# Two multi-branch attention layers, a gated-recurrence layer and a mixture of experts

A Trainium2 kernel in Tile, and a series of changes to it. Each change is traced through the code, then its result is given.

The kernel keeps 256 tokens of width 1024 in `X` and runs `layer1` for two layers, then a layer that joins a gated recurrence to neighbourhood attention, then 16 experts with 32 tokens each. Projection weights come through `load_raw` into five `wr` slots, and `W` splits each that it loads into a high and a low part that `mm` multiplies in three matmuls. The generators from `mod_group` are advanced by `step` inside `W`, so that modulation vectors are computed between projections. Many working buffers are views that `Carve` cuts from the five `big` tiles, first by `LAYOUT1` and then by `LAYOUT2`, and matmul results go through eight PSUM banks in the pools `pmm`, `psc` and `ptp`. The framework derives all semaphores from the accesses in code order, so the order of the Python lines decides which write a read sees.

## The inputs

The reference program's inputs, by name, type and shape:

~~~text
x: float32 [1, 256, 1024]
c: float32 [1, 1024]
w_ada: float32 [2, 1024, 3072]
b_ada: float32 [2, 3072]
g_pre: float32 [2, 1024]
g_post: float32 [2, 1024]
w_in: float32 [2, 1024, 7328]
g_q: float32 [2, 256]
w_uq: float32 [2, 256, 768]
g_kv: float32 [2, 128]
w_ukv: float32 [2, 128, 1024]
sink: float32 [2, 8]
lam_q1: float32 [2, 64]
lam_k1: float32 [2, 64]
lam_q2: float32 [2, 64]
lam_k2: float32 [2, 64]
g_sub: float32 [2, 128]
w_o_mla: float32 [2, 512, 1024]
w_o_swa: float32 [2, 512, 1024]
w_o_diff: float32 [2, 512, 1024]
w_out: float32 [2, 1024, 1024]
rel_bias: float32 [32, 12]
c_2: float32 [1, 1024]
ctx_2: float32 [1, 256, 1024]
c_ctx_2: float32 [1024]
w_mod_2: float32 [1, 1024, 6144]
b_mod_2: float32 [1, 6144]
g_pre1_2: float32 [1, 1024]
g_post1_2: float32 [1, 1024]
g_pre2_2: float32 [1, 1024]
g_post2_2: float32 [1, 1024]
w_in_2: float32 [1, 1024, 4096]
w_out_2: float32 [1, 1024, 1024]
na_rpb_2: float32 [1, 8, 15, 31]
hg_lb_logits_2: float32 [2, 512]
hg_norm_2: float32 [1, 128]
w_router_2: float32 [1, 1024, 16]
w_gate_2: float32 [1, 16, 1024, 2752]
w_up_2: float32 [1, 16, 1024, 2752]
w_down_2: float32 [1, 16, 2752, 1024]
~~~

## The kernel

This version passes the check below. Parts that the changes do not touch are left out, as marked.

~~~python
import math
from contextlib import ExitStack
import numpy as np
import concourse.bass as bass
import concourse.tile as tile
from concourse import mybir
from concourse._compat import with_exitstack
F32 = mybir.dt.float32
F32R = mybir.dt.float32r
U32 = mybir.dt.uint32
AF = mybir.ActivationFunctionType
ALU = mybir.AluOpType
AX = mybir.AxisListType
PSUM = bass.MemoryType.PSUM
P = 128
S = 256
D = 1024
KC = D // P
EPS = 1e-6
NEG = -1e30
HID = 2752
E = 16
CAP = 32
SL = 704
RAW = 1024
NRAW = 5
NSPL = 3
POOL_EVERY = 2
NL = 5
NW2 = 5
NW3 = 4
STAGE = None
def _fm(w, c0, n):
    return w[:, c0:c0 + n].reshape(-1, P, n).transpose(1, 0, 2).reshape(P, -1)
def _tm(w, k0, k1, c0, n):
    return w[k0 * P:k1 * P, c0:c0 + n].reshape(k1 - k0, P, n).transpose(1, 0, 2).reshape(P, -1)
def _tiles1(l, w_ada, w_in, w_uq, w_ukv, w_o, w_out):
    out = []
    def add(key, n, fn):
        out.append(((l,) + key, n, fn))
# ... lines 41 to 45 left out
    def uq(k):
        w = w_uq[l]
        r = w.reshape(256, 8, 96)[:, :, 64:96].reshape(256, 8, 2, 16)[:, :, ::-1].reshape(256, 256)
        return np.concatenate([w, r], axis=1)[k * P:(k + 1) * P]
# ... lines 50 to 55 left out
                def mk(i=i):
                    w = w_in[l][:, c0:c0 + 512].reshape(D, 2, 4, 64).transpose(0, 2, 1, 3).reshape(D, 512)
                    return _fm(w, i * P, P)
            else:
                def mk(i=i):
                    return _fm(w_in[l], c0 + i * P, P)
            add((name, i), 1024, mk)
    def tm(name, c0):
        for h in range(4):
            add((name, h), 1024, lambda h=h: _tm(w_in[l], 2 * h, 2 * h + 2, c0, 512))
    fm("za", 416, 4)
    fm("qb", 928, 4, True)
    fm("kvb", 1440, 2)
    fm("zb", 1696, 4)
# ... lines 70 to 82 left out
FM2 = (("qn", 0), ("kn", 512), ("qh", 1536), ("zf", 2048), ("zb", 2560))
TM2 = (("vn", 1024), ("ih", 3072), ("gh", 3584))
def _tiles2(w_mod, w_in, w_out, w_router):
    out = []
    def add(key, n, fn):
        out.append((("m",) + key, n, fn))
# ... lines 89 to 111 left out
def _offsets():
    off, o = {}, 0
    for key, n, _ in _all_tiles():
        off[key] = (o, n)
        o += n * P
    return off, o
def _pack_weights(a):
    off, tot = _offsets()
    flat = np.empty(tot, np.float32)
    for key, n, fn in _all_tiles(a):
        o, _ = off[key]
        flat[o:o + n * P] = np.ascontiguousarray(fn()).reshape(-1)
    return flat
WD_MAIN = 10 * 4 * 512
WD_ROW = WD_MAIN + 1536
# ... lines 127 to 141 left out
COLS = (("c", 8), ("c2", 8), ("cctx", 8), ("b_ada", 48), ("g_pre", 16), ("g_post", 16), ("g_q", 4), ("g_kv", 2),
        ("g_sub", 2), ("b_mod", 48), ("g_pre1", 8), ("g_post1", 8), ("g_pre2", 8), ("g_post2", 8), ("hgn", 1),
        ("lb", 8))
def _col_offsets():
    off, o = {}, 0
    for n, w in COLS:
        off[n] = (o, o + w)
        o += w
    return off, o
def _pack_cols(a):
    src = dict(c=a["c"], c2=a["c_2"], cctx=a["c_ctx_2"], b_ada=a["b_ada"], g_pre=a["g_pre"], g_post=a["g_post"],
               g_q=a["g_q"], g_kv=a["g_kv"], g_sub=a["g_sub"], b_mod=a["b_mod_2"], g_pre1=a["g_pre1_2"],
               g_post1=a["g_post1_2"], g_pre2=a["g_pre2_2"], g_post2=a["g_post2_2"], hgn=a["hg_norm_2"],
               lb=a["hg_lb_logits_2"])
    return np.ascontiguousarray(np.concatenate([np.asarray(src[n]).reshape(-1, P).T for n, _ in COLS], axis=1))
def _pack_rows(a):
    return np.ascontiguousarray(np.concatenate([np.asarray(a[n]).reshape(-1) for n in
                                                ("sink", "lam_q1", "lam_k1", "lam_q2", "lam_k2")])[None, :])
def _t5_bucket(rel):
    bounds = (1, 2, 3, 4, 5, 6, 7, 8, 12, 16, 23, 32, 46, 64, 91)
    n = np.abs(rel)
    return np.where(rel > 0, 16, 0) + np.searchsorted(np.array(bounds), n, side="right")
CST = (("ident", 128), ("tokid", 2))
# ... lines 165 to 167 left out
CSTS = (CST, CST1, CST2, CST3)
def _cst_offsets(cst=CST):
    off, o = {}, 0
    for n, w in cst:
        off[n] = (o, o + w)
        o += w
    return off, o
# ... lines 175 to 218 left out
    def __init__(self, hi, lo):
        self.hi, self.lo = hi, lo
    def __getitem__(self, i):
        return Op(self.hi[i], self.lo[i])
    def r(self, pat, **kw):
        return Op(self.hi.rearrange(pat, **kw), self.lo.rearrange(pat, **kw))
# ... lines 225 to 230 left out
)
LAYOUT2 = (
    (("f0", 512), ("f1", 512), ("qh", 512), ("kk0", 512), ("kk0", 512)),
    (("sp0", 1024), ("sp1", 1024), ("kpT0", 512)),
    (("kk1", 512), ("kk1", 512), ("qd0", 512), ("qd0", 512), ("d1s0", 512)),
    (("qd1", 512), ("qd1", 512), ("d1s1", 512), ("kp0", 512), ("kp1", 512)),
    (("ihx", 1024), ("am0", 512), ("am1", 512), ("kpT1", 512)),
)
class Carve:
    def __init__(self, big, pool, layout):
        self.big, self.pool, self.places, self.turn = big, pool, {}, {}
        for c, row in enumerate(layout):
            o = 0
            for tag, n in row:
                self.places.setdefault(tag, []).append((c, o, n))
                o += n
            assert o <= HID
    def tile(self, shape, dt, name=None, tag=None, bufs=None):
        if tag not in self.places:
            return self.pool.tile(shape, dt, name=name, tag=tag, bufs=bufs)
        k = self.turn.get(tag, 0)
        self.turn[tag] = k + 1
        c, o, n = self.places[tag][k % len(self.places[tag])]
        size = math.prod(shape[1:])
        assert size <= n and shape[0] == P
        v = self.big[c][:, o:o + size]
        if dt != F32:
            v = v.bitcast(dt)
        if len(shape) == 2:
            return v
        d = "abcd"[:len(shape) - 1]
        return v.rearrange("p (%s) -> p %s" % (" ".join(d), " ".join(d)), **dict(zip(d, shape[1:])))
@with_exitstack
def tile_kernel(ctx, tc, x_d, ctx_d, wf_d, wg_d, wu_d, wd_d, cols_d, rows_d, relb_d, rpb_d, cst_d, cst1_d, cst2_d, cst3_d, out_d):
    nc = tc.nc
    OFF, _ = _offsets()
    CO, ncol = _col_offsets()
    KO = {}
    for g in CSTS:
        KO.update(_cst_offsets(g)[0])
    persist = ctx.enter_context(tc.tile_pool(name="persist", bufs=1))
    small = ctx.enter_context(tc.tile_pool(name="small", bufs=4))
    mw1 = ctx.enter_context(tc.tile_pool(name="mw1", bufs=NL))
    t1 = ctx.enter_context(ExitStack())
    right = t1.enter_context(ExitStack())
    wr = right.enter_context(tc.tile_pool(name="wr", bufs=NRAW, side="right"))
    ws = right.enter_context(tc.tile_pool(name="ws", bufs=NSPL, side="right"))
    mid = right.enter_context(tc.tile_pool(name="mid", bufs=1, side="right"))
    left = t1.enter_context(ExitStack())
    wA = left.enter_context(tc.tile_pool(name="wA", bufs=1))
    pmm = ctx.enter_context(tc.tile_pool(name="pmm", bufs=3, space=PSUM))
    psc = ctx.enter_context(tc.tile_pool(name="psc", bufs=3, space=PSUM))
    ptp = ctx.enter_context(tc.tile_pool(name="ptp", bufs=2, space=PSUM))
    cols = persist.tile([P, ncol], F32, name="cols")
    nc.sync.dma_start(cols, cols_d)
    X = persist.tile([P, 2, D], F32, name="X")
    cst = persist.tile([P, P + 2], F32, name="cst")
    nc.sync.dma_start(cst, cst_d)
    ident = cst[:, 0:P]
    big = [mw1.tile([P, HID], F32, name="big%d" % i, tag="mw") for i in range(NL)]
    w1 = Carve(big, wA, LAYOUT1)
    cst1 = w1.tile([P, 640], F32, name="cst1", tag="cst1")
    def K(t, n):
        return t[:, KO[n][0]:KO[n][1]]
    def col(n, a=0, b=None):
        o0, o1 = CO[n]
        return cols[:, o0 + a:(o1 if b is None else o0 + b)]
    mhalf = persist.tile([P, 16], F32, name="mhalf")
    nc.vector.memset(mhalf, -0.5)
    ones = persist.tile([P, 1], F32, name="ones")
    nc.vector.memset(ones, 1.0)
    cnt = {"n": 0}
    def uid(s):
        cnt["n"] += 1
        return "%s_%d" % (s, cnt["n"])
    def st(n, nm="s", dt=F32, p=P):
        return small.tile([p, n], dt, name=uid(nm), tag="%s%d" % (nm, n))
    def dump(src):
        nc.sync.dma_start(out_d.rearrange("o (t p) d -> p (o t) d", p=P), src)
    def mm(ps, a, b, start, stop):
        nc.tensor.matmul(ps, a.hi, b.hi, start=start, stop=False)
        nc.tensor.matmul(ps, a.hi, b.lo, start=False, stop=False)
        nc.tensor.matmul(ps, a.lo, b.hi, start=False, stop=stop)
    def f32mm(ps, a, b, start=True, stop=True):
        nc.tensor.matmul(ps, a, b, start=start, stop=stop)
    def rstd(ss, n, scale=1.0, nm="rs"):
        w = ss.shape[1]
        v = st(w, nm)
        nc.vector.tensor_scalar(v, ss, scale / n, EPS, ALU.mult, ALU.add)
        nc.gpsimd.tensor_tensor(v, v, mhalf[:ss.shape[0], :w], ALU.pow)
        return v
    def ps_of(pool, tag):
        def f():
            return pool.tile([P, 512], F32, name=uid(tag), tag=tag)
        return f
    ps_mm, ps_sc, ps_tp = ps_of(pmm, "mm"), ps_of(psc, "sc"), ps_of(ptp, "tp")
    def load_raw(key):
        o, n = OFF[key]
        t = wr.tile([P, RAW], F32, name=uid("w"), tag="w")
        nc.sync.dma_start(t[:, :n], bass.AP(wf_d.tensor, wf_d.offset + o, [[n, P], [1, n]]))
        return t[:, :n]
    def split_to(dst, src):
        nc.scalar.copy(dst.hi, src)
        nc.vector.tensor_tensor(dst.lo, src, dst.hi.bitcast(F32), ALU.subtract)
    later = []
    def step():
        if later:
            if next(later[0], None) is None:
                later.pop(0)
                step()
    def W(key):
        cnt["w"] = cnt.get("w", 0) + 1
        if cnt["w"] % 2:
            step()
        t = load_raw(key)
        n = t.shape[1]
        hi = ws.tile([P, RAW], F32R, name=uid("wh"), tag="wh")[:, :n]
        lo = ws.tile([P, RAW], F32R, name=uid("wl"), tag="wl")[:, :n]
        nc.scalar.copy(hi, t)
        eng = nc.gpsimd if POOL_EVERY and cnt["w"] % POOL_EVERY == 0 else nc.vector
        eng.tensor_tensor(lo, t, hi.bitcast(F32), ALU.subtract)
        return Op(hi, lo)
    def fm_alloc(pool, tag, n, bufs=2):
        out = []
        for i in range(n // 4):
            hi = pool.tile([P, 4, S], F32R, name=uid(tag), tag=tag + "h", bufs=bufs)
            lo = pool.tile([P, 4, S], F32R, name=uid(tag), tag=tag + "l", bufs=bufs)
            out += [Op(hi[:, j], lo[:, j]) for j in range(4)]
        return out
    def silu_cols(src, n):
        th = st(n, "sc")
        nc.scalar.activation(th, src, AF.Tanh, scale=0.5)
        nc.vector.tensor_scalar(th, th, 1.0, 0.5, ALU.add, ALU.mult)
        r = persist.tile([P, n], F32, name=uid("silc"))
        nc.vector.tensor_tensor(r, th, src, ALU.mult)
        return r
# ... lines 367 to 369 left out
    def mod_group(keys, jobs):
        accs = [w1.tile([P, D], F32, name=uid("macc"), tag="macc", bufs=2) for _ in jobs]
        for k, key in enumerate(keys):
            yield True
            w = load_raw(key)
            for (c, _, _), acc in zip(jobs, accs):
                if k == 0:
                    nc.vector.tensor_scalar(acc, w, c[:, 0:1], None, ALU.mult)
                else:
                    nc.vector.scalar_tensor_tensor(acc, w, c[:, k:k + 1], acc, ALU.mult, ALU.add)
        for (_, out, bias), acc in zip(jobs, accs):
            tp = ps_tp()
            for i in range(8):
                f32mm(tp[:, i:i + 1], acc[:, i * P:(i + 1) * P], ones)
            nc.vector.tensor_tensor(out, tp[:, 0:8], bias, ALU.add)
    def bcast_row(src, dst):
        for hf in range(2):
            tp = ps_tp()
            for i in range(4):
                f32mm(tp[:, i * P:(i + 1) * P], src[:, 4 * hf + i:4 * hf + i + 1].to_broadcast([P, P]), ident)
            nc.vector.tensor_copy(dst[:, hf * 512:(hf + 1) * 512], tp)
    modv = [persist.tile([P, 24], F32, name="mod%d" % l) for l in range(2)]
    m2 = persist.tile([P, 48], F32, name="m2")
    mc = persist.tile([P, 16], F32, name="mc")
    def mods1(l, q):
        return mod_group([(l, "ada", q, k) for k in range(8)],
                  [(cact, modv[l][:, 8 * q:8 * q + 8], col("b_ada", 24 * l + 8 * q, 24 * l + 8 * q + 8))])
    def mods2(q):
        jobs = [(cact2, m2[:, 8 * q:8 * q + 8], col("b_mod", 8 * q, 8 * q + 8))]
        if q < 2:
            jobs.append((cactc, mc[:, 8 * q:8 * q + 8], col("b_mod", 8 * q, 8 * q + 8)))
        return mod_group([("m", "mod", q, k) for k in range(8)], jobs)
    def normalise(src, xn):
        ss = st(2, "ss")
        nc.scalar.activation(xn[:, 0], src[:, 0], AF.Square, accum_out=ss[:, 0:1])
        nc.vector.tensor_tensor_reduce(xn[:, 1], src[:, 1], src[:, 1], 1.0, 0.0, ALU.mult, ALU.add, accum_out=ss[:, 1:2])
        r = rstd(ss, D)
        nc.vector.tensor_scalar(xn[:, 0], src[:, 0], r[:, 0:1], None, ALU.mult)
        nc.scalar.mul(xn[:, 1], src[:, 1], r[:, 1:2])
    def transposed(xn, a, b, dst, pool):
        for i in range(0, KC, 2):
            tp = ps_tp()
            for j in range(2):
                for t in range(2):
                    nc.tensor.transpose(tp[:, j * S + t * P:j * S + (t + 1) * P], xn[:, t, (i + j) * P:(i + j + 1) * P],
                                        ident)
            for j in range(2):
                k = i + j
                s = tp[:, j * S:(j + 1) * S]
                f = pool.tile([P, S], F32, name=uid("h32"), tag="h32", bufs=2)
                nc.scalar.activation(dst[k].hi, s, AF.Identity, bias=b[:, k:k + 1], scale=a[:, k:k + 1])
                nc.vector.tensor_scalar(f, s, a[:, k:k + 1], b[:, k:k + 1], ALU.mult, ALU.add)
                nc.vector.tensor_tensor(dst[k].lo, f, dst[k].hi.bitcast(F32), ALU.subtract)
    def fm_proj(keys, hT, emit):
        for i in range(0, len(keys), 2):
            o = ps_mm()
            for j in range(2):
                w = W(keys[i + j]).r("p (k c) -> p k c", k=KC)
                for k in range(KC):
                    mm(o[:, j * S:(j + 1) * S], w[:, k], hT[k], k == 0, k == KC - 1)
            emit(i // 2, o.rearrange("p (j s) -> p j s", j=2))
# ... lines 431 to 440 left out
    def ks(name, n, pre):
        return [pre + (name, i) for i in range(n)]
    def silu2(dst, ps):
        nc.scalar.activation(dst, ps, AF.Tanh, scale=0.5)
        nc.vector.scalar_tensor_tensor(dst, dst, 1.0, ps, ALU.add, ALU.mult)
    def finish():
        while later:
            step()
    nc.sync.dma_start(X, x_d.rearrange("o (t p) d -> p (o t) d", p=P))
    xn0 = wA.tile([P, 2, D], F32, name="xn0", tag="xn")
# ... lines 451 to 454 left out
    trow = nc.dram_tensor("rel_rows", [12, 512], F32, kind="Internal").ap()
    def rel_rows():
        relb = w1.tile([P, 12], F32, name="relb", tag="relb")
# ... lines 458 to 460 left out
        onehot = w1.tile([P, 512], F32, name="onehot", tag="og")
        nc.sync.dma_start(onehot, cst1_d[:, 640:1152])
        tps = ps_tp()
        f32mm(tps[:12], relb[:33], onehot[:33])
        tsb = w1.tile([P, 512], F32, name="tsb", tag="rp")
        nc.vector.tensor_copy(tsb[:12], tps[:12])
        nc.sync.dma_start(trow, tsb[:12])
    def rel_tile(h):
        t = w1.tile([P, 384], F32, name=uid("rel"), tag="rel", bufs=2)
        nc.sync.dma_start(t, bass.AP(trow.tensor, trow.offset + h * 512, [[1, P], [1, 384]]))
        return t
    sink = persist.tile([P, 16], F32, name="sink")
    lam = persist.tile([P, 2], F32, name="lam")
    lam_init = [0.8 - 0.6 * math.exp(-0.3 * l) for l in range(2)]
    def lambdas():
        nc.sync.dma_start(sink, rows_d[:, 0:16].to_broadcast([P, 16]))
        rows = w1.tile([P, 512], F32, name="rows", tag="og")
# ... lines 478 to 490 left out
    def back(a):
        d = [list(x) for x in a.ap]
        return bass.AP(a.tensor, a.offset + (d[-1][1] - 1) * d[-1][0], d[:-1] + [[-d[-1][0], d[-1][1]]])
    def tiles_back(a):
        return back(a.rearrange("p j (t q) -> p (j t) q", t=2))
    def softmax_rows(sc, bias, sinkcol, half):
        mx = st(2, "mx")
        if bias is not None:
            for t in range(2):
                nc.vector.tensor_tensor_reduce(sc[:, t], sc[:, t], bias[:, (1 - t) * P:(1 - t) * P + S], 1.0, -3e38,
                                               ALU.add, ALU.max, accum_out=mx[:, t:t + 1])
        else:
# ... lines 503 to 509 left out
        p = w1.tile([P, 2, S], F32, name=uid("p"), tag="p", bufs=3)
        for t in range(2):
            nc.scalar.activation(p[:, t], sc[:, t], AF.Exp, bias=nm[:, t:t + 1], accum_out=sm[:, t:t + 1])
        if sinkcol is not None:
            es = st(2, "es")
            nc.scalar.activation(es, nm, AF.Exp, bias=sinkcol)
            nc.vector.tensor_tensor(sm, sm, es, ALU.add)
        r = st(2, "r")
# ... lines 518 to 521 left out
    def transpose_p(p, rev):
        tp = ps_tp()
        for kt in range(2):
            for t in range(2):
                nc.tensor.transpose(tp[:, kt * S + t * P:kt * S + (t + 1) * P], p[:, t, kt * P:(kt + 1) * P], ident)
        PT = w1.tile([P, 2, S], F32, name=uid("PT"), tag="PT", bufs=2)
# ... lines 528 to 530 left out
    def layer1(l, xn, after_tok, before_out):
        L = (l,)
        md = modv[l]
        A = st(8, "modA")
        nc.vector.scalar_tensor_tensor(A, md[:, 8:16], 1.0, col("g_pre", 8 * l, 8 * l + 8), ALU.add, ALU.mult)
        B = md[:, 0:8]
        if xn is None:
            xn = w1.tile([P, 2, D], F32, name=uid("xn"), tag="xn")
# ... lines 539 to 541 left out
        cqT = w1.tile([P, 2, S], F32, name=uid("cqT"), tag="cqT")
        ckvT = w1.tile([P, S], F32, name=uid("ckvT"), tag="ckvT")
        ps_kr = ps_sc()
        def on_tok(t, ps):
            ss = st(2, "ss")
            u = w1.tile([P, 416], F32, name=uid("tok"), tag="tok", bufs=2)
# ... lines 548 to 559 left out
            nc.scalar.mul(u[:, 256:384], ps[:, 256:384], r[:, 1:2])
            tp = ps_tp()
            for i in range(3):
                nc.tensor.transpose(tp[:, i * P:(i + 1) * P], u[:, i * P:(i + 1) * P], ident)
# ... lines 564 to 570 left out
        def gate_fm(name):
            z = w1.tile([P, 4, S], F32, name=uid("z"), tag="z", bufs=2)
            def on(i, ps):
                silu2(z[:, 2 * i:2 * i + 2], ps)
            fm_proj(ks(name, 4, L), hT, on)
            return z
        za = gate_fm("za")
        qm = w1.tile([P, 8, S], F32, name=uid("qm"), tag="qm")[:96]
        km = w1.tile([P, 8, S], F32, name=uid("km"), tag="km")[:96]
        vm = w1.tile([P, 2, 512], F32, name=uid("vm"), tag="v", bufs=2)
# ... lines 581 to 586 left out
        for g in range(4):
# ... lines 588 to 597 left out
            tmp = w1.tile([P, 2, S], F32, name=uid("rp"), tag="rp")[:96]
# ... lines 599 to 613 left out
        def attend(pair, qk, bias, sinkcols, v_of, z, oT):
# ... lines 615 to 629 left out
            f = w1.tile([P, S], F32, name=uid("o32"), tag="o32", bufs=2)
# ... lines 631 to 636 left out
        y = w1.tile([P, KC, S], F32, name=uid("y"), tag="qm")
        def gate_cols(b, i):
            g = w1.tile([P, 2, S], F32, name=uid("g"), tag="g", bufs=4)
            def on(_, ps):
                nc.scalar.activation(g, ps, AF.Tanh, scale=0.5)
            fm_proj([L + ("g%d" % b, 2 * i + j) for j in range(2)], hT, on)
            return g
# ... lines 644 to 660 left out
        qb = w1.tile([P, 4, S], F32, name=uid("qb"), tag="q", bufs=2)
        kb = w1.tile([P, S], F32, name=uid("kb"), tag="kb")
        vb = w1.tile([P, 2, P], F32, name=uid("vb"), tag="vb")
        def on_qb(i, ps):
            nc.scalar.mul(tiles_back(qb[:, 2 * i:2 * i + 2]), ps.rearrange("p j (t q) -> p (j t) q", t=2), 0.125)
        fm_proj(ks("qb", 4, L), hT, on_qb)
        def on_kvb(i, ps):
            nc.scalar.copy(kb, ps[:, 0])
            u = w1.tile([P, S], F32, name=uid("vbT"), tag="vbT")
# ... lines 670 to 677 left out
        for pr in range(4):
            bias = [rel_tile(2 * pr), rel_tile(2 * pr + 1)]
            def qk(j, pr=pr):
                h = 2 * pr + j
                g = h // 4
                return qb[64 * g:64 * g + 64, h % 4], kb[64 * g:64 * g + 64]
            attend(pr, qk, bias, sink[:, 8 * l + 2 * pr:8 * l + 2 * pr + 2],
                   lambda j, kt, pr=pr: vb[:, kt, 64 * (pr // 2):64 * (pr // 2) + 64], zb, oTb)
        g0 = [gate_cols(0, i) for i in range(4)]
        branch_out(0, oTa, g0)
        qc = w1.tile([P, 4, S], F32, name=uid("qc"), tag="q", bufs=2)
        kz = w1.tile([P, 2, 4 * S], F32, name=uid("kz"), tag="km")
        kc = kz[:, 0].rearrange("p (k s) -> p k s", k=4)
        def on_qc(i, ps):
            nc.scalar.mul(tiles_back(qc[:, 2 * i:2 * i + 2]), ps.rearrange("p j (t q) -> p (j t) q", t=2), 0.125)
        fm_proj(ks("qc", 4, L), hT, on_qc)
        def on_kc(i, ps):
            nc.vector.tensor_copy(kc[:, 2 * i:2 * i + 2], ps)
        fm_proj(ks("kc", 4, L), hT, on_kc)
        vc = w1.tile([P, 2, 512], F32, name=uid("vc"), tag="v", bufs=2)
        def on_vc(t, ps):
            nc.vector.tensor_copy(vc[:, t], ps)
        tm_proj(ks("vc", 4, L), 512, hT, on_vc)
        zc = kz[:, 1].rearrange("p (t c) -> p t c", t=2)
        def on_zc(t, ps):
            silu2(zc[:, t], ps)
# ... lines 704 to 707 left out
        ocs = w1.tile([P, 2, 512], F32, name=uid("ocs"), tag="z", bufs=2)
        for h in range(4):
            bias = rel_tile(8 + h)
            scs = [ps_sc().rearrange("p (t s) -> p t s", t=2) for _ in range(2)]
            for t in range(2):
                for j in range(2):
                    f32mm(scs[j][:, t], qc[64 * j:64 * j + 64, h, t * P:(t + 1) * P], kc[64 * j:64 * j + 64, h])
            (p0, r0), (p1, r1) = [softmax_rows(scs[j], bias, None, False) for j in range(2)]
            nc.vector.tensor_scalar(r1, r1, lam[:, l:l + 1], None, ALU.mult)
            for t in range(2):
                nc.vector.tensor_scalar(p0[:, t], p0[:, t], r0[:, t:t + 1], None, ALU.mult)
                nc.vector.scalar_tensor_tensor(p0[:, t], p1[:, t], r1[:, t:t + 1], p0[:, t], ALU.mult, ALU.add)
            at = transpose_p(p0, True)
            po = ps_tp()
            for t in range(2):
                for kt in range(2):
# ... lines 724 to 726 left out
        for t in range(2):
            heads_out(ocs[:, t], zc[:, t], gsub, oTc, t, w1.tile([P, 512], F32, name=uid("og"), tag="og"))
# ... lines 729 to 732 left out
        gpb = w1.tile([P, D], F32, name=uid("gpb"), tag="gpb")
# ... lines 734 to 739 left out
    def heads_out(o, z, gcol, oT, t, og):
# ... lines 741 to 744 left out
        for h in range(4):
            nc.vector.scalar_tensor_tensor(og[:, h * P:(h + 1) * P], o[:, h * P:(h + 1) * P], r[:, h:h + 1],
                                           z[:, h * P:(h + 1) * P], ALU.mult, ALU.mult)
        tp = ps_tp()
        for h in range(4):
            nc.tensor.transpose(tp[:, h * P:(h + 1) * P], og[:, h * P:(h + 1) * P], ident)
# ... lines 751 to 755 left out
    def token_out(keys, aT, scl, gpb, pool, tag):
        ys = pool.tile([P, 2, D], F32, name=uid("ys"), tag=tag)
        ss = st(4, "ss")
        for n in range(2):
            def on(t, ps, n=n):
                nc.scalar.activation(ys[:, t, n * 512:(n + 1) * 512], ps, AF.Square, scale=scl,
                                     accum_out=ss[:, 2 * t + n:2 * t + n + 1])
                nc.vector.tensor_tensor(ys[:, t, n * 512:(n + 1) * 512], ps, gpb[:, n * 512:(n + 1) * 512], ALU.mult)
# ... lines 764 to 772 left out
    knc = mid.tile([P, 4, S], F32, name="knc")
    vnc = mid.tile([P, 2, 512], F32, name="vnc")
    S0 = [mid.tile([P, 4, P], F32, name="S0_%d" % d) for d in range(2)]
    zeros = mid.tile([P, S], F32, name="zeros")
    lbv = persist.tile([P, 4], F32, name="lbv")
    omlb = persist.tile([P, 4], F32, name="omlb")
    A1 = persist.tile([P, 8], F32, name="A1")
    Ac = persist.tile([P, 8], F32, name="Ac")
    A2 = persist.tile([P, 8], F32, name="A2")
# ... lines 782 to 795 left out
    def forget(keys, i, hT, kk, f):
        def on(_, o):
            nc.scalar.activation(f, o, AF.Sigmoid)
            nc.scalar.activation(kk, o, AF.Sigmoid, scale=-1.0)
            for j in range(2):
                h = 2 * i + j
                nc.vector.tensor_scalar(f[:, j], f[:, j], omlb[:, h:h + 1], lbv[:, h:h + 1], ALU.mult, ALU.add)
                nc.gpsimd.tensor_scalar(kk[:, j], kk[:, j], omlb[:, h:h + 1], None, ALU.mult)
        fm_proj(keys, hT, on)
    def scan(out, f, rev):
        return (back(out), back(f)) if rev else (out, f)
    C = ("m",)
    def ctx_norm(pool, xtag, jtag, jb, ttag, tpool):
        cx = pool.tile([P, 2, D], F32, name=uid("cx"), tag=xtag)
        nc.sync.dma_start(cx, ctx_d.rearrange("o (t p) d -> p (o t) d", p=P))
        cj = pool.tile([P, D], F32, name=uid("cj"), tag=jtag, bufs=jb)
# ... lines 812 to 821 left out
    def ctx_first():
        nc.vector.scalar_tensor_tensor(Ac, mc[:, 8:16], 1.0, col("g_pre1"), ALU.add, ALU.mult)
        hc["T"] = ctx_norm(w1, "km", "macc", 2, "oT", w1)
    def ctx_keys():
        hcT = hc["T"]
        def on_knc(i, ps):
            nc.scalar.copy(knc[:, 2 * i:2 * i + 2], ps)
        fm_proj(ks("kn", 4, C), hcT, on_knc)
        def on_vnc(t, ps):
            nc.scalar.copy(vnc[:, t], ps)
        tm_proj(ks("vn", 4, C), 512, hcT, on_vnc)
    def ctx_values(hcT):
        ihc = wA.tile([P, 2, 512], F32, name="ihc", tag="q", bufs=2)
        def on_ihc(t, ps):
            nc.scalar.copy(ihc[:, t], ps)
        tm_proj(ks("ih", 4, C), 512, hcT, on_ihc)
        return ihc
    def ctx_gates(hcT, d, i):
        fk = wA.tile([P, 2, 2, S], F32, name=uid("fk"), tag="z", bufs=2)
        gk = wA.tile([P, 2, 2, S], F32, name=uid("gk"), tag="v", bufs=2)
        f, kk, g = fk[:, 0], fk[:, 1], gk[:, 0]
        forget([C + ("zb" if d else "zf", 2 * i + j) for j in range(2)], i, hcT, kk, f)
        for j in range(2):
            if d == 0:
                nc.vector.memset(g[:, j, S - 1:S], 1.0)
                o, q = scan(g[:, j, 0:S - 1], f[:, j, 1:S], True)
            else:
                nc.vector.memset(g[:, j, 0:1], 1.0)
                o, q = scan(g[:, j, 1:S], f[:, j, 0:S - 1], False)
            nc.vector.tensor_tensor_scan(o, q, zeros[:, 0:S - 1], 1.0, ALU.mult, ALU.add)
        nc.gpsimd.tensor_tensor(kk, kk, g, ALU.mult)
        return kk, gk[:, 1]
    def ctx_state(ihc, d, i, G):
        kk, kt = G
        tp = ps_tp()
        for j in range(2):
            for t in range(2):
                nc.tensor.transpose(tp[:, j * S + t * P:j * S + (t + 1) * P], kk[:, j, t * P:(t + 1) * P], ident)
        nc.vector.tensor_copy(kt, tp.rearrange("p (j s) -> p j s", j=2))
        so = ps_tp()
        for j in range(2):
            h = 2 * i + j
            for t in range(2):
                f32mm(so[:, j * P:(j + 1) * P], kt[:, j, t * P:(t + 1) * P], ihc[:, t, h * P:(h + 1) * P], t == 0, t == 1)
        nc.vector.tensor_copy(S0[d][:, 2 * i:2 * i + 2], so[:, 0:2 * P].rearrange("p (h v) -> p h v", h=2))
    def biases():
        rel_rows()
        lambdas()
# ... lines 870 to 880 left out
    G1 = persist.tile([P, 8], F32, name="G1")
    G2 = persist.tile([P, 8], F32, name="G2")
    nc.vector.scalar_tensor_tensor(A1, m2[:, 8:16], 1.0, col("g_pre1"), ALU.add, ALU.mult)
    nc.vector.scalar_tensor_tensor(A2, m2[:, 32:40], 1.0, col("g_pre2"), ALU.add, ALU.mult)
    nc.vector.tensor_tensor(G1, m2[:, 16:24], col("g_post1"), ALU.mult)
    nc.vector.tensor_tensor(G2, m2[:, 40:48], col("g_post2"), ALU.mult)
    ba = Carve(big, wA, LAYOUT2)
    ihx = ba.tile([P, 2, 4, P], F32, tag="ihx")
    amat = [ba.tile([P, 2, S], F32, tag="am%d" % d) for d in range(2)]
    d1s = [ba.tile([P, 2, S], F32, tag="d1s%d" % d) for d in range(2)]
    def hg_tiles():
        return [[ba.tile([P, 2, S], F32, tag="%s%d" % (n, d)) for n in ("f", "kk", "qd", "kp")] for d in range(2)]
    def ch(a):
        return a.rearrange("p h (n c) -> p (h n) c", c=32)
    def hg_gates(i, T):
        qh = ba.tile([P, 2, S], F32, tag="qh")
        def on_qh(_, ps):
            nc.scalar.copy(qh, ps)
        fm_proj([C + ("qh", 2 * i + j) for j in range(2)], hT, on_qh)
        res = []
        for d, nm in enumerate(("zf", "zb")):
# ... lines 902 to 905 left out
            fe = ch(f)[:, :, edge:edge + 1]
            nc.gpsimd.tensor_copy(ch(d1s[d])[:, :, edge:edge + 1], fe)
            nc.gpsimd.memset(fe, 0.0)
            for j in range(2):
                o, q = scan(f[:, j], f[:, j], d == 1)
                _, q1 = scan(f[:, j], d1s[d][:, j], d == 1)
                nc.vector.tensor_tensor_scan(o, q, q1, 0.0, ALU.mult, ALU.add)
            ebe = st(16, "ebe")
            nc.vector.tensor_copy(ebe.unsqueeze(2), ch(f)[:, :, fin:fin + 1])
            nc.gpsimd.tensor_tensor(qd, qh, f, ALU.mult)
            for j in range(2):
                nc.vector.reciprocal(kp[:, j], f[:, j])
            nc.vector.tensor_tensor(kk, kk, kp, ALU.mult)
            nc.gpsimd.tensor_tensor(ch(kp), ch(kk), ebe.unsqueeze(2).to_broadcast([P, 16, 32]), ALU.mult)
            res.append((kk, qd, kp, ebe))
        return res
    def hg_within(R):
        kpTs = []
        for d in range(2):
            kk, qd, kp, _ = R[d]
            pa = ps_sc()
            for j in range(2):
                for t in range(2):
                    f32mm(pa[:, j * S + t * P:j * S + (t + 1) * P], kk[:, j, t * P:(t + 1) * P], qd[:, j, t * P:(t + 1) * P])
            nc.vector.copy_predicated(amat[d].rearrange("p h (t c) -> p (h t) c", t=2),
                                      masks[d].unsqueeze(1).to_broadcast([P, 4, P]), pa.rearrange("p (x c) -> p x c", x=4))
            kpT = ba.tile([P, 2, 2, P], F32, tag="kpT%d" % d)
            tp = ps_tp()
            for j in range(2):
                for t in range(2):
                    nc.tensor.transpose(tp[:, j * S + t * P:j * S + (t + 1) * P], kp[:, j, t * P:(t + 1) * P], ident)
            nc.scalar.copy(kpT, tp.rearrange("p (j t c) -> p j t c", j=2, t=2))
            kpTs.append(kpT)
        return kpTs
    def hg_states(h, R, kpTs):
        j = h % 2
        for c in range(4):
            nc.gpsimd.tensor_copy(ihx[32 * c:32 * c + 32, :, c, :], ih[32 * c:32 * c + 32, :, h * P:(h + 1) * P])
        sps = spx if j else [ba.tile([P, 8, P], F32, tag="sp%d" % d) for d in range(2)]
        for d in range(2):
            ebe, sp = R[d][3], sps[d]
            order = list(range(8)) if d == 0 else list(range(7, -1, -1))
            nc.scalar.copy(sp[:, order[0]], S0[d][:, h])
            for t in ((0, 1) if d == 0 else (1, 0)):
                pk = ps_sc()
                f32mm(pk, kpTs[d][:, j, t], ihx[:, t].rearrange("p c v -> p (c v)"))
                for n in order:
                    if n // 4 != t or n == order[7]:
                        continue
                    nx = order[order.index(n) + 1]
                    nc.vector.scalar_tensor_tensor(sp[:, nx], sp[:, n], ebe[:, 8 * j + n:8 * j + n + 1],
                                                   pk[:, (n % 4) * P:(n % 4 + 1) * P], ALU.mult, ALU.add)
        return sps
    def hg_out(h, R, sps):
        j = h % 2
        po = ps_tp()
        for t in range(2):
            ov = po[:, t * P:(t + 1) * P]
            for d in range(2):
                nc.tensor.matmul(ov, amat[d][:, j, t * P:(t + 1) * P], ih[:, t, h * P:(h + 1) * P], start=d == 0,
                                 stop=False, skip_group_check=True)
            for d in range(2):
                for c in range(4):
                    nc.tensor.matmul(ov[32 * c:32 * c + 32], R[d][1][:, j, t * P + 32 * c:t * P + 32 * c + 32],
                                     sps[d][:, 4 * t + c], start=False, stop=d == 1, skip_group_check=True)
        nc.scalar.copy(oh[:, :, h * P:(h + 1) * P], po[:, 0:S].rearrange("p (t c) -> p t c", t=2))
    lower_bounds()
    hcT = ctx_norm(wA, "km", "q", 2, "oT", wA)
    ihc = ctx_values(hcT)
    units = [(d, i) for d in range(2) for i in range(2)]
    G = []
    for n, u in enumerate(units):
        G.append(ctx_gates(hcT, *u))
        if n:
            ctx_state(ihc, *units[n - 1], G[n - 1])
    for v in d1s + amat + [ihx]:
        nc.gpsimd.memset(v, 0.0)
    xn = wA.tile([P, 2, D], F32, name="xn2", tag="xn")
    normalise(X, xn)
    hT = fm_alloc(wA, "hT", KC)
    transposed(xn, A1, B1, hT, wA)
    ohgh = wA.tile([P, 2, 2, 512], F32, name="ohgh", tag="km")
    oh, gh = ohgh[:, 0], ohgh[:, 1]
    def rotate(dst, src):
# ... lines 990 to 994 left out
        tmp = wA.tile([P, 2, S], F32, name=uid("rt"), tag="gpb")
        nc.vector.tensor_tensor(tmp, pr, sn, ALU.mult)
        nc.gpsimd.tensor_tensor(src, src, cs, ALU.mult)
        nc.gpsimd.tensor_tensor(dst, src.rearrange("p j (t q) -> p (j t) q", t=2),
                                tmp.rearrange("p j (t q) -> p (j t) q", t=2), ALU.add)
    def on_kn(i, ps):
        u = wA.tile([P, 2, S], F32, name=uid("ku"), tag="PT", bufs=2)
        nc.scalar.copy(u, ps)
        rotate(kr[:, 2 * i:2 * i + 2].rearrange("p j (t q) -> p (j t) q", t=2), u)
    def on_qn(i, ps):
        u = wA.tile([P, 2, S], F32, name=uid("qu"), tag="PT", bufs=2)
        nc.vector.tensor_scalar(u, ps, 0.125, None, ALU.mult)
        nc.scalar.mul(tiles_back(qn[:, 2 * i:2 * i + 2]), ps.rearrange("p j (t q) -> p (j t) q", t=2), 0.125)
        rotate(tiles_back(qr[:, 2 * i:2 * i + 2]), u)
    def on_vn(t, ps):
        nc.scalar.copy(vn[:, t], ps)
    def on_gh(t, ps):
        nc.scalar.activation(gh[:, t], ps, AF.Tanh, scale=0.5)
        nc.gpsimd.tensor_scalar(gh[:, t], gh[:, t], 1.0, None, ALU.add)
    R0 = hg_gates(0, hg_tiles())
    ctx_state(ihc, *units[3], G[3])
    ih = wA.tile([P, 2, 512], F32, name="ih", tag="q", bufs=2)
    def on_ih(t, ps):
        nc.scalar.copy(ih[:, t], ps)
    tm_proj(ks("ih", 4, C), 512, hT, on_ih)
    cst2 = wA.tile([P, 960], F32, name="cst2", tag="v", bufs=2)
    nc.sync.dma_start(cst2, cst2_d)
# ... lines 1022 to 1024 left out
    spxx = wA.tile([P, 2, 8, P], F32, name="spx", tag="xn")
    spx = [spxx[:, d] for d in range(2)]
    kr = wA.tile([P, 4, S], F32, name="kr", tag="v", bufs=2)
# ... lines 1028 to 1031 left out
    qn = wA.tile([P, 4, S], F32, name="qn", tag="z", bufs=2)
    qr = wA.tile([P, 4, S], F32, name="qr", tag="z", bufs=2)
# ... lines 1034 to 1037 left out
    vn = wA.tile([P, 2, 512], F32, name="vn", tag="q", bufs=2)
# ... lines 1039 to 1046 left out
    og = wA.tile([P, 2, 512], F32, name="og2", tag="xn")
    for t in range(2):
        heads_out(oh[:, t], gh[:, t], hgn, mixT[4:8], t, og[:, t])
    gpb = wA.tile([P, D], F32, name="gpb2", tag="gpb")
    bcast_row(G1, gpb)
    oacc = {}
    def out_part(n, h, first=False, last=False):
        w = W(C + ("wout", n, h)).r("p (k c) -> p k c", k=2)
        if first:
            oacc[n, 0] = ps_mm()
            oacc[n, 1] = ps_sc() if n else ps_mm()
        for t in range(2):
            for k in range(2):
                mm(oacc[n, t], mixT[2 * h + k][:, t * P:(t + 1) * P], w[:, k], first and k == 0, last and k == 1)
    for n in range(0 if STAGE == "mix" else 2):
        out_part(n, 2, first=True)
        out_part(n, 3)
    def na_scores(pr, j, t, rp):
        lo = 64 * j
        p = wA.tile([P, 512], F32, name=uid("pn"), tag="PT", bufs=2)
        sc = ps_sc()
        f32mm(sc[:, 0:S], qr[lo:lo + 64, pr, t * P:(t + 1) * P], kr[lo:lo + 64, pr])
        f32mm(sc[:, S:2 * S], qn[lo:lo + 64, pr, t * P:(t + 1) * P], knc[lo:lo + 64, pr])
# ... lines 1070 to 1074 left out
        nc.vector.tensor_scalar(m1, mx[:, 0:1], mx[:, 1:2], -1.0, ALU.max, ALU.mult)
        nc.scalar.activation(p, sc, AF.Exp, bias=m1, accum_out=sm)
        r = st(1, "r")
        nc.vector.reciprocal(r, sm)
        nc.vector.tensor_scalar(p, p, r, None, ALU.mult)
        return p
    def na_back(p, t, PT):
        tp = ps_tp()
        for kt in range(4):
            nc.tensor.transpose(tp[:, kt * P:(kt + 1) * P], p[:, kt * P:(kt + 1) * P], ident)
        nc.scalar.copy(back(PT[:, :, t * P:(t + 1) * P]), tp.rearrange("p (x q) -> p x q", x=4))
    def na_values(pr, PTs):
        ps = ps_tp()
        for kt in range(4):
            for j in range(2):
# ... lines 1090 to 1094 left out
    for pr in range(4):
        PTs = []
        rp = wA.tile([P, 2, 2, 4, 64], F32, name=uid("rpb"), tag="hTl", bufs=2)
        for j in range(2):
            for t in range(2):
                for r in range(2):
                    nc.sync.dma_start(rp[64 * r:64 * r + 64, j, t],
                                      bass.AP(rpb_d.tensor, rpb_d.offset + (2 * pr + j) * 465 + (6 - 2 * t + r) * 31 + 15 - 63,
                                              [[1, 64], [31, 4], [1, 64]]))
            nc.gpsimd.tensor_tensor(rp[:, j], rp[:, j],
                                    K(cst2, "namask").unsqueeze(1).unsqueeze(1).to_broadcast([P, 2, 4, 64]), ALU.add)
            PT = wA.tile([P, 4, S], F32, name=uid("PTn"), tag="hTh", bufs=2)
# ... lines 1107 to 1115 left out
    if STAGE == "mix":
        yy = wA.tile([P, 8, S], F32, name="yy", tag="xn")
# ... lines 1118 to 1123 left out
    ys = wA.tile([P, 2, 2, 512], F32, name="ys", tag="xn")
    XT = wA.tile([P, 2, KC, P], F32, name="XT", tag="km")
    r2 = []
    for t in range(2):
# ... lines 1128 to 1134 left out
        for n in range(2):
            xv = X[:, t, n * 512:(n + 1) * 512]
            nc.vector.scalar_tensor_tensor(xv, ys[:, t, n], r, xv, ALU.mult, ALU.add)
            tp = ps_tp()
            for k in range(4):
                nc.tensor.transpose(tp[:, k * P:(k + 1) * P], xv[:, k * P:(k + 1) * P], ident)
# ... lines 1141 to 1146 left out
    wrt = wA.tile([P, KC, E], F32, name="wrt", tag="h32", bufs=2)
    o, n = OFF[C + ("rt",)]
    nc.sync.dma_start(wrt, bass.AP(wf_d.tensor, wf_d.offset + o, [[n, P], [E, KC], [1, E]]))
    blkc = wA.tile([E, 512], F32, name="blkc", tag="v", bufs=2)
    nc.sync.dma_start(blkc, cst3_d[:E, KO["blk"][0]:KO["blk"][1]])
    wra = wA.tile([P, KC, E], F32, name="wra", tag="h32", bufs=2)
    nc.vector.tensor_tensor(wra, wrt, A2.unsqueeze(2).to_broadcast([P, KC, E]), ALU.mult)
    pb = ps_tp()
    for k in range(KC):
        f32mm(pb[:, 0:E], B2[:, k:k + 1].to_broadcast([P, P]), wrt[:, k], k == 0, k == KC - 1)
    rb = st(E, "rb")
    nc.vector.tensor_copy(rb, pb[:, 0:E])
    affT = wA.tile([E, S], F32, name="affT", tag="z", bufs=2)
    for t in range(2):
        lg = ps_sc()
        for k in range(KC):
            f32mm(lg[:, 0:E], XT[:, t, k], wra[:, k], k == 0, k == KC - 1)
        af = st(E, "af")
        nc.vector.scalar_tensor_tensor(af, lg[:, 0:E], r2[t], rb, ALU.mult, ALU.add)
        mx, sm = st(1, "mx"), st(1, "sm")
        nc.vector.tensor_reduce(mx, af, AX.X, ALU.max, negate=True)
        nc.scalar.activation(af, af, AF.Exp, bias=mx, accum_out=sm)
        nc.vector.reciprocal(sm, sm)
        nc.vector.tensor_scalar(af, af, sm, None, ALU.mult)
        tp = ps_tp()
        nc.tensor.transpose(tp[:E, 0:P], af, ident)
        nc.vector.tensor_copy(affT[:, t * P:(t + 1) * P], tp[:E, 0:P])
    top = wA.tile([E, 4, CAP], F32, name="top", tag="z", bufs=2)
# ... lines 1175 to 1182 left out
    blk = wA.tile([E, E, CAP], F32, name="blkidx", tag="PT", bufs=2)
    bl = blk.rearrange("p e c -> p (e c)")
    ibs = []
    for e0, e1, ps in ((0, 4, ps_mm()), (4, E, ps_mm())):
        nc.vector.tensor_tensor(blk[:, e0:e1], blkc.rearrange("p (e c) -> p e c", e=E)[:, e0:e1],
                                idxf.unsqueeze(1).to_broadcast([E, e1 - e0, CAP]), ALU.mult)
        f32mm(ps[:, e0 * CAP:e1 * CAP], ones[:E].to_broadcast([E, P]), bl[:, e0 * CAP:e1 * CAP])
        ibs.append(ps)
    sel = persist.tile([P, 2, E], F32, name="sel")
    for i, src in enumerate((idxf, vals)):
        rep = wA.tile([E, 4, CAP], F32, name=uid("rep"), tag="q", bufs=2)
# ... lines 1194 to 1199 left out
    mw2 = ctx.enter_context(tc.tile_pool(name="mw2", bufs=NW2, side="right", reuse_waits="tile"))
    mw3 = ctx.enter_context(tc.tile_pool(name="mw3", bufs=NW3, reuse_waits="tile"))
    me = ctx.enter_context(tc.tile_pool(name="me", bufs=1, reuse_waits="tile"))
    iota = me.tile([P, S], F32, name="iota")
    nc.sync.dma_start(iota, cst3_d[:, KO["iota"][0]:KO["iota"][1]])
    oneh = me.tile([P, 2, E * CAP], F32, name="oneh")
    def gather(g):
# ... lines 1207 to 1210 left out
        xs = me.tile([P, KC, P], F32, name=uid("xsT"), tag="xsT", bufs=2)
# ... lines 1212 to 1224 left out
    acc = me.tile([P, 2, D], F32, name="acc")
    z64 = me.tile([P, 64], F32, name="z64")
    nc.vector.memset(z64, 0.0)
    ns = [0]
    def slot():
# ... lines 1230 to 1235 left out
        return p.tile([P, HID], F32, name=uid("mw"), tag="mw")
    def bank(pool, tag):
        return pool.tile([P, 512], F32, name=uid(tag), tag=tag)
    xs = gather(0)
    gpb2 = me.tile([P, D], F32, name="gpb3")
    for e in range(E):
# ... lines 1242 to 1256 left out
        hid = me.tile([P, 2, 352], F32, name=uid("hid"), tag="hid")
# ... lines 1258 to 1267 left out
        hT = me.tile([P, 6, P], F32, name=uid("hidT"), tag="hidT")
# ... lines 1269 to 1295 left out
        yd = me.tile([P, 2, 512], F32, name=uid("yd"), tag="yd")
        nc.scalar.copy(yd[:, 0], pd[0])
        nc.vector.tensor_copy(yd[:, 1], pd[1])
        pt = me.tile([P, S], F32, name=uid("pt"), tag="pt", bufs=2)
# ... lines 1300 to 1309 left out
    fj = me.tile([P, 2, 512], F32, name="fj", tag="yd")
# ... lines 1311 to 1340 left out
def kernel(**inputs):
# ... lines 1342 to 1345 left out
    args = [nc.dram_tensor(n, a.shape, mybir.dt.from_np(a.dtype), kind="ExternalInput").ap() for n, a in arrays.items()]
    args.append(nc.dram_tensor("out_0_dram", (1, S, D), F32, kind="ExternalOutput").ap())
# ... lines 1348 to 1352 left out
~~~

## The check

Each version is built for the chip and then run in the instruction-level simulator with its race detector on. The run must end, and the outputs must be finite and agree with the reference within bounds. A version can fail by a data race (a PSUM bank conflict among them), a semaphore race, a deadlock, NaN or inf, wrong values, a read of memory that it has not written, or a refusal by the build. The simulator fills memory that was never written with NaN and refuses most reads of bytes that still belong to an earlier tile. Tile gives a tile its slot at its first write; tiles of one tag take their slots in the order in which the code first writes them, while other ready work may be reordered; a deadlock over slots is found when the kernel is built.

## Change 1, to the kernel above

~~~diff
--- before.py
+++ after.py
@@ -29,6 +29,9 @@
 NL = 5
 NW2 = 5
 NW3 = 4
+MODN = 2
+STEPN = 3
+STEPD = 4
 STAGE = None
 def _fm(w, c0, n):
     return w[:, c0:c0 + n].reshape(-1, P, n).transpose(1, 0, 2).reshape(P, -1)
@@ -234,7 +237,7 @@
     (("sp0", 1024), ("sp1", 1024), ("kpT0", 512)),
     (("kk1", 512), ("kk1", 512), ("qd0", 512), ("qd0", 512), ("d1s0", 512)),
     (("qd1", 512), ("qd1", 512), ("d1s1", 512), ("kp0", 512), ("kp1", 512)),
-    (("ihx", 1024), ("am0", 512), ("am1", 512), ("kpT1", 512)),
+    (("kp0", 512), ("kp1", 512), ("am0", 512), ("am1", 512), ("kpT1", 512)),
 )
 class Carve:
     def __init__(self, big, pool, layout):
@@ -340,7 +343,7 @@
                 step()
     def W(key):
         cnt["w"] = cnt.get("w", 0) + 1
-        if cnt["w"] % 2:
+        if cnt["w"] % STEPD < STEPN:
             step()
         t = load_raw(key)
         n = t.shape[1]
@@ -885,7 +888,6 @@
     nc.vector.tensor_tensor(G1, m2[:, 16:24], col("g_post1"), ALU.mult)
     nc.vector.tensor_tensor(G2, m2[:, 40:48], col("g_post2"), ALU.mult)
     ba = Carve(big, wA, LAYOUT2)
-    ihx = ba.tile([P, 2, 4, P], F32, tag="ihx")
     amat = [ba.tile([P, 2, S], F32, tag="am%d" % d) for d in range(2)]
     d1s = [ba.tile([P, 2, S], F32, tag="d1s%d" % d) for d in range(2)]
     def hg_tiles():
@@ -939,22 +941,21 @@
         return kpTs
     def hg_states(h, R, kpTs):
         j = h % 2
-        for c in range(4):
-            nc.gpsimd.tensor_copy(ihx[32 * c:32 * c + 32, :, c, :], ih[32 * c:32 * c + 32, :, h * P:(h + 1) * P])
         sps = spx if j else [ba.tile([P, 8, P], F32, tag="sp%d" % d) for d in range(2)]
+        pk = [ps_sc(), ps_sc(), ps_sc(), ps_tp()]
+        for d in range(2):
+            for t in ((0, 1) if d == 0 else (1, 0)):
+                q = (2 * d + t) * P
+                for c in range(4):
+                    f32mm(pk[c][:, q:q + P], kpTs[d][32 * c:32 * c + 32, j, t], ih[32 * c:32 * c + 32, t, h * P:(h + 1) * P])
         for d in range(2):
             ebe, sp = R[d][3], sps[d]
             order = list(range(8)) if d == 0 else list(range(7, -1, -1))
             nc.scalar.copy(sp[:, order[0]], S0[d][:, h])
-            for t in ((0, 1) if d == 0 else (1, 0)):
-                pk = ps_sc()
-                f32mm(pk, kpTs[d][:, j, t], ihx[:, t].rearrange("p c v -> p (c v)"))
-                for n in order:
-                    if n // 4 != t or n == order[7]:
-                        continue
-                    nx = order[order.index(n) + 1]
-                    nc.vector.scalar_tensor_tensor(sp[:, nx], sp[:, n], ebe[:, 8 * j + n:8 * j + n + 1],
-                                                   pk[:, (n % 4) * P:(n % 4 + 1) * P], ALU.mult, ALU.add)
+            for n, nx in zip(order, order[1:]):
+                q = (2 * d + n // 4) * P
+                nc.vector.scalar_tensor_tensor(sp[:, nx], sp[:, n], ebe[:, 8 * j + n:8 * j + n + 1], pk[n % 4][:, q:q + P],
+                                               ALU.mult, ALU.add)
         return sps
     def hg_out(h, R, sps):
         j = h % 2
@@ -978,7 +979,7 @@
         G.append(ctx_gates(hcT, *u))
         if n:
             ctx_state(ihc, *units[n - 1], G[n - 1])
-    for v in d1s + amat + [ihx]:
+    for v in d1s + amat:
         nc.gpsimd.memset(v, 0.0)
     xn = wA.tile([P, 2, D], F32, name="xn2", tag="xn")
     normalise(X, xn)
~~~

The change replaces the `ihx` matmuls in `hg_states` by 32-partition matmuls into four `pk` banks, gives `kp0` and `kp1` a second place, and makes `W` step on three calls in four. Two things are to be checked: whether three `ps_sc` tiles and one `ps_tp` tile can be held together until the last `sp` update, and whether the faster stepping keeps `macc` and `wr` slots obtainable.

`psc` has three slots and `ptp` two, one bank each. `pa` in `hg_within` is released by `copy_predicated`, which needs nothing from the `hg_states` calls after it. The `pk` tiles then take three slots and one. All 16 matmuls precede the 14 updates, which read only `sp`, `ebe` and `pk`, so no further bank is wanted meanwhile. Bank `pk[c]` gets only row group `32 * c`, at `q` = 0, 128, 256 and 384. The Trainium skill's page "PSUM — Partial Sum Buffer" says a first matmul clears bits, not data, so all four slices survive. Chunk `n` = 4t + c reads exactly its slice, summed over its own 32 rows.

After 1, 2, 3 and 4 calls `W` has stepped 1, 2, 2 and 3 times, against 1, 1, 2 and 2 formerly, so no modulation column comes later. Each raw tile is read in the resume that loads it, so no `wr` slot is kept over a yield. Only `later[0]` runs, with at most two `acc` tiles for two slots. The two-job generators fill `mc`, which `ctx_first` reads, so `cj` meets at most one `acc`.

Verdict: it passes the check.

Result: the version passed the check.

## Change 2, on top of change 1

This one passes the check and is taken as given; a later change starts from it.

~~~diff
--- before.py
+++ after.py
@@ -381,10 +381,13 @@
                 else:
                     nc.vector.scalar_tensor_tensor(acc, w, c[:, k:k + 1], acc, ALU.mult, ALU.add)
         for (_, out, bias), acc in zip(jobs, accs):
-            tp = ps_tp()
-            for i in range(8):
-                f32mm(tp[:, i:i + 1], acc[:, i * P:(i + 1) * P], ones)
-            nc.vector.tensor_tensor(out, tp[:, 0:8], bias, ALU.add)
+            for i in range(0, 8, MODN):
+                if MODN < 8:
+                    yield True
+                tp = ps_tp()
+                for j in range(i, i + MODN):
+                    f32mm(tp[:, j - i:j - i + 1], acc[:, j * P:(j + 1) * P], ones)
+                nc.vector.tensor_tensor(out[:, i:i + MODN], tp[:, 0:MODN], bias[:, i:i + MODN], ALU.add)
     def bcast_row(src, dst):
         for hf in range(2):
             tp = ps_tp()
~~~

## Change 3, on top of change 2

~~~diff
--- before.py
+++ after.py
@@ -237,7 +237,7 @@
     (("sp0", 1024), ("sp1", 1024), ("kpT0", 512)),
     (("kk1", 512), ("kk1", 512), ("qd0", 512), ("qd0", 512), ("d1s0", 512)),
     (("qd1", 512), ("qd1", 512), ("d1s1", 512), ("kp0", 512), ("kp1", 512)),
-    (("kp0", 512), ("kp1", 512), ("am0", 512), ("am1", 512), ("kpT1", 512)),
+    (("ihx", 1024), ("am0", 512), ("am1", 512), ("kpT1", 512)),
 )
 class Carve:
     def __init__(self, big, pool, layout):
~~~

The change puts an `ihx` entry back in the last row of `LAYOUT2` in place of the second places of `kp0` and `kp1`. Two things are to be checked: whether the first pair's `kp` is read by `hg_within` before the second `hg_gates` writes the same columns, and whether `am0`, `am1` and `kpT1` keep columns that no other live view uses.

`places["kp0"]` now holds one entry, columns 1536 to 2048 of `big[3]`, and `places["kp1"]` one, columns 2048 to 2560. Both pairs of heads thus get the same `kp` columns. A `kp` is written in `hg_gates` and last read by the transposes into `tp` in `hg_within`; `hg_states` takes `R[d][3]` and `kpTs`, and `hg_out` takes `R[d][1]`. The kernel above gives `kp0` and `kp1` exactly these single places and passes the check, and no diff on the way here touches a call of `hg_gates` or `hg_within`. The transposes of the first pair therefore precede the second `reciprocal` in the code, and the framework makes that write wait for them.

In the last row `ihx` takes columns 0 to 1024, the width that the two `kp` entries took. `am0` still starts at 1024, `am1` at 1536 and `kpT1` at 2048, and the row ends at 2560, under `HID` = 2752. In the version it starts from, no line asks `ba` for the tag `ihx`, so its columns stay idle and overlap nothing live.

Verdict: it passes the check.

Result: the version passed the check.

## Change 4, to the kernel above

~~~diff
--- before.py
+++ after.py
@@ -29,6 +29,9 @@
 NL = 5
 NW2 = 5
 NW3 = 4
+MODN = 2
+STEPN = 3
+STEPD = 4
 STAGE = None
 def _fm(w, c0, n):
     return w[:, c0:c0 + n].reshape(-1, P, n).transpose(1, 0, 2).reshape(P, -1)
@@ -939,8 +942,6 @@
         return kpTs
     def hg_states(h, R, kpTs):
         j = h % 2
-        for c in range(4):
-            nc.gpsimd.tensor_copy(ihx[32 * c:32 * c + 32, :, c, :], ih[32 * c:32 * c + 32, :, h * P:(h + 1) * P])
         sps = spx if j else [ba.tile([P, 8, P], F32, tag="sp%d" % d) for d in range(2)]
         for d in range(2):
             ebe, sp = R[d][3], sps[d]
~~~

The change removes the `nc.gpsimd.tensor_copy` loop that copies `ih` into `ihx` in `hg_states`, and adds the constants `MODN`, `STEPN` and `STEPD`. Two things are to be checked: whether `ihx` holds the current head's `ih` blocks when `f32mm(pk, ...)` reads it, and whether the new constants leave the stepping in `W` and the pieces in `mod_group` as they were.

`ihx` is written at one remaining place, the loop `for v in d1s + amat + [ihx]:`, which sets all 1024 columns on 128 partitions to 0.0. The removed copies were the only lines that carried `ih` into it. Both `f32mm(pk, kpTs[d][:, j, t], ...)` calls of each direction therefore multiply `kpT` by zeros, and all 512 columns of every `pk` are 0. The bytes are written, so the read is allowed and finite.

`MODN`, `STEPN` and `STEPD` are bound once and read by no printed line. `W` still tests `cnt["w"] % 2`, and `mod_group` still closes with one `ps_tp` tile of eight columns per job, so that place holds.

The update `sp[:, nx]` = `sp[:, n]` times `ebe` plus the `pk` slice loses its last term in all 7 steps of each direction. Every state after the first is then only the decayed `S0`, without the keys and values of the chunks passed. `hg_out` multiplies these states by `qd` and adds the products into `po`, which is copied to `oh`, so the recurrence branch delivers wrong values to the output.

Verdict: it gives wrong values.

Result: the version gave wrong values.

~~~text
output 0 (1, 256, 1024): relative error 1.631e-01 (under 2e-2 is asked for); farthest at (0, 186, 610): -1.5208048820495605 for 6.662601470947266
~~~
